# A change to a kernel

A Trainium2 kernel in raw Bass. Each change is traced through the code before it is run; then its result is given, and at the end why.

## The inputs

From the reference program:

~~~python
D_MODEL = 1024
BATCH = 1
SEQ = 512
DEPTH = 1
N_MEM = 256
D_MIX = D_MODEL
D_A = D_MIX // 4
D_B = D_MIX // 4
D_C = D_MIX // 2
H_A = 4
H_B = 4
H_C = 4
DH_A = D_A // H_A
DH_B = D_B // H_B
DH_C = D_C // H_C
CHUNK = 128
CONV_B = 31
CONV_C = 4
CONV_F = 3
N_XHEADS = 4
DH_X = D_MODEL // N_XHEADS
D_FF = ((8 * D_MODEL // 3 + 255) // 256) * 256
D_IN = 2 * D_A + 2 * D_B + 2 * D_C + 2 * H_C
RMS_EPS = 1e-6
LN_EPS = 1e-5
DEPTH_2 = 2
NSA_HEADS = 8
NSA_KV_GROUPS = 2
NSA_HPG = NSA_HEADS // NSA_KV_GROUPS
NSA_HEAD_DIM = 64
NSA_WIDTH = NSA_HEADS * NSA_HEAD_DIM
NSA_KV_WIDTH = NSA_KV_GROUPS * NSA_HEAD_DIM
NSA_N_KV = 6
CMP_BLOCK = 32
CMP_STRIDE = 16
SEL_BLOCK = 64
SEL_TOP_N = 16
WINDOW = 512
NSA_QBLOCK = 64
POOL_WINDOWS = (2, 4, 8, 16)
POOL_GROUPS = len(POOL_WINDOWS)
POOL_WIDTH = D_MODEL - NSA_WIDTH
POOL_GROUP_DIM = POOL_WIDTH // POOL_GROUPS
A_IN = NSA_WIDTH + NSA_N_KV * NSA_KV_WIDTH + 3 * NSA_HEADS + POOL_WIDTH
GLA_HEADS = 4
GLA_KEY_WIDTH = D_MODEL // 2
def setup_inputs(seed=0):
    out = dict(first_inputs(seed))
    for name, value in second_inputs(seed + 1).items():
        if name != "x":
            out[name + "_2"] = value
    return out
def setup_inputs(seed=0):
    import zlib
    import numpy as np
    out = dict(_drawn_inputs(seed))
    spreads = {}
    factors = {'b_igate': 64.0,
     'ln_a_g': 8.0,
     'ln_a_b': 8.0,
     'conv_b_b': 4.263,
     'gn_b_g': 8.0,
     'gn_b_b': 8.0,
     'conv_c_b': 3.972,
     'hn_c_g': 7.498,
     'skip_c': 8.0,
     'norm_x_g': 8.0,
     'norm_mem_g': 8.0,
     'norm_ffn_g': 4.052,
     'conv_f_b': 5.231,
     'a_cmp_pos_2': 7.066,
     'a_cmp_b1_2': 39.956,
     'c_gate_b_2': 5.258}
    for name, (base, spread) in spreads.items():
        noise = np.random.default_rng([zlib.crc32(name.encode()), seed]).standard_normal(out[name].shape)
        drawn = base * np.exp(spread * noise) if base else spread * noise
        out[name] = __import__('jax').numpy.asarray(drawn.astype(out[name].dtype))
    for name, factor in factors.items():
        out[name] = (out[name] * factor).astype(out[name].dtype)
    return out
~~~

## The kernel

This version passes the check below. Parts that the changes do not touch are left out, as marked.

~~~python
from contextlib import ExitStack
import numpy as np
import concourse.bass as bass
from concourse import mybir
F32 = mybir.dt.float32
F32R = mybir.dt.float32r
BF16 = mybir.dt.bfloat16
ACT = mybir.ActivationFunctionType
ALU = mybir.AluOpType
AX = mybir.AxisListType
P = 128
D = 1024
S = 512
# ... lines 14 to 32 left out
START, END = {}, {}
# ... lines 34 to 37 left out
N_TILES = _at
NORMS = ["mix", "mem", "xat", "ffn", "fin", "ln1a", "ln2a", "ln1b", "ln2b"]
LAYER_NORMS = NORMS[5:]
KEPT = ["ln1a", "ln2a", "ln1b"]
LATE = ["xat", "ffn", "fin"]
BEFORE_STAGE = {"mix": "mix_in", "xat": "xq", "ffn": "glu0", "fin": "nsa_in", "ln1a": "mlp_a", "ln2a": "gla_in",
# ... lines 44 to 68 left out
    at, out = 0, {}
# ... lines 70 to 80 left out
def weight_stream(i):
    w_in, w_up, w_down = i["w_in"][0], i["w_up"][0], i["w_down"][0]
    a_in, c_in = i["a_w_in_2"][0], i["c_w_in_2"][0]
    tiles = []
# ... lines 85 to 87 left out
        per = TILE // width
# ... lines 89 to 98 left out
    first = len(tiles)
# ... lines 100 to 103 left out
    memory = tiles[first:]
    for at, tile in zip(K_TILE + V_TILE, memory):
        tiles[first + at] = tile
# ... lines 107 to 158 left out
    for name, (at, n) in where.items():
# ... lines 160 to 220 left out
def memory_map(nc):
    m = {}
    at = 16512
# ... lines 224 to 257 left out
    end = nc.sbuf_usable_end
# ... lines 259 to 264 left out
    assert e <= end, (e, end)
# ... lines 266 to 278 left out
    assert e <= end
# ... lines 280 to 286 left out
    assert e <= end, (e, end)
# ... lines 288 to 293 left out
    e = fill(arena, [("a_g", [S]), ("q_g", [4, S]), ("k_g", [4, S]), ("v_g", [TB, D]), ("gz", [S]), ("gt", [S]),
                     ("gb", [S]), ("decay", [4, 8]), ("ss_g", [TB]), ("rstd_g", [TB])])
    assert e <= end, (e, end)
    fill(y, [("att_g", [2, TB, P]), ("kd_tok", [2, TB, P]), ("kt_g", [4, S])])
# ... lines 298 to 307 left out
        self.misc = ctx.enter_context(nc.psum_tensor("misc", [P, 4, 512], F32))[:]
# ... lines 309 to 320 left out
    def sem(self, name):
        if name not in self.sems:
            self.sems[name] = self.ctx.enter_context(self.nc.semaphore(name))
        return self.sems[name]
# ... lines 325 to 332 left out
class Parts:
    def __init__(self, first, n, rest):
        self.first, self.n, self.rest = first, n, rest
    def __getitem__(self, at):
        rows, k = at
        return self.first[rows, k] if k < self.n else self.rest[rows, k]
class Own:
    def __init__(self, engine, sem, base=0):
        self.engine, self.sem, self.base, self.n = engine, sem, base, 0
# ... lines 342 to 350 left out
def blk(b, n=P):
    return slice(b * n, (b + 1) * n)
def bf(ap):
    return ap.bitcast(F32)
def tensor_program(pr, pe):
    nc, m, acc, misc, sem = pr.nc, pr.m, pr.acc, pr.misc, pr.sem
    mm, turn = nc.tensor.matmul, nc.tensor.transpose
# ... lines 358 to 378 left out
    def opening_of(t0, first_tile, hi, lo, high, ready, before, kc=KC, also=None, ready_before=None):
# ... lines 380 to 394 left out
    def pair_opening(t0, hi, lo, high, ready, before, alone, free, also=None):
# ... lines 396 to 419 left out
    def tokens(t0, width, hi, lo, blocks, ready=None, beside=None, banks=None):
        per = TILE // width
        tiles = KC // per
        for j in range(tiles):
            pe.wait_ge(sem("weights_split"), t0 + j + 1)
            w_hi, w_lo = (m[w][:, (t0 + j) % RING].rearrange("p k n -> p (k n)") for w in ("w_hi", "w_lo"))
            for b in range(blocks):
                per_bank = 512 // width
                first, final = b % per_bank == 0, b % per_bank == per_bank - 1
                if banks is None:
                    if j == 0 and first:
# ... lines 431 to 434 left out
                for i in range(per):
                    k = j * per + i
                    mm(out, hi[:, k, blk(b)], w_hi[:, blk(i, width)], start=k == 0 and first, stop=False)
# ... lines 438 to 447 left out
        before = chunks_before(norm)
# ... lines 449 to 463 left out
    def stage(name, hi, lo, n, at=0, norm=None):
# ... lines 465 to 474 left out
    def sum_features(name, part):
# ... lines 476 to 481 left out
        first = N_TILES if name == LAYER_NORMS[-1] else START[BEFORE_STAGE[name]]
        pe.wait_ge(sem("tile_out"), first)
        mm(misc[:, 0, :], ones, m["h"][:, KC - 1], start=False, stop=True).then_inc(sem("ln_mean"), 1)
        sum_squares(name)
        if first < N_TILES:
            idle_products(4, first % RING)
# ... lines 488 to 532 left out
        bank = pr.values_bank(j // 2)
# ... lines 534 to 612 left out
    for head in range(1, 4):
# ... lines 614 to 703 left out
    def glu_group(g, first=0):
        t0, n, before = START["glu%d" % g], GLU_GROUPS[g], sum(GLU_GROUPS[:g])
        for j in range(first, 2 * n):
# ... lines 707 to 716 left out
    def nsa_tile(j, after=None):
# ... lines 718 to 725 left out
    def compress(first):
        def after(k):
            for at in (first + 2 * k, first + 2 * k + 1):
# ... lines 729 to 797 left out
        bank = misc[:, 2 + tb % 2]
# ... lines 799 to 840 left out
    for g in (2, 3):
        pool_out(g)
    n_values(len(BATCHES) - 1)
    def nsa_opening():
        first = START["nsa_out"]
        slots = [(first + j) % RING for j in range(3)]
        for j in range(3):
            claim(first + j)
        for k in (4, 5, 6, 7, 0, 1, 2, 3):
            if k >= 4:
                pe.wait_ge(sem("pool_high"), k - 3)
            elif k == 0:
                pe.wait_ge(sem("n_y_high"), TB)
            for slot in slots:
                mm(acc[:, slot], m["w_hi"][:, slot, k], y_hi[:, k], start=k == 4, stop=False)
                mm(acc[:, slot], m["w_lo"][:, slot, k], y_hi[:, k], start=False, stop=False)
            if k >= 4:
                pe.wait_ge(sem("n_pool"), k - 3)
            elif k == 0:
                pe.wait_ge(sem("n_y"), TB)
            for slot in slots:
                last = mm(acc[:, slot], m["w_hi"][:, slot, k], y_lo[:, k], start=False, stop=k == 3)
                if k == 3:
                    last.then_inc(sem("tile_done"), 1)
    def normed_stage(name, norm):
        for c in range(3, KC):
            if c == HALF + 1:
                sum_features(norm, 0)
            dense(START[name] + c, (START[name] + c) % RING, y_hi, y_lo)
        sum_features(norm, 1)
    def mlp_group(name, g, norm, high, next_norm=None):
        t0 = g * 16 + START[name]
        opening(t0, START[name], norm)
        for j in range(3, 8):
            dense(t0 + j, (START[name] + j) % RING, x_hi, x_lo)
        opening_of(t0 + 8, START[name] + 8, y_hi, y_lo, high, "tile_out", g * 8, ready_before=t0)
        for c in range(3, KC):
            if next_norm and c == HALF + 1:
                sum_features(next_norm, 0)
            dense(t0 + 8 + c, (START[name] + 8 + c) % RING, y_hi, y_lo)
        if next_norm:
            sum_features(next_norm, 1)
    def mlp(name, norm, high, next_norm):
        with pe.Fori(0, GROUPS - 1) as g:
            mlp_group(name, g, norm, high)
        mlp_group(name, GROUPS - 1, norm, high, next_norm)
    nsa_opening()
    normed_stage("nsa_out", "ln1a")
    mlp("mlp_a", "ln1a", "mlp_a_high", "ln2a")
    stage("gla_in", x_hi, x_lo, 4, norm="ln2a")
    gate_w2 = pr.view("gate_w2").rearrange("p (h n) -> p h n", h=4)
    pe.wait_ge(sem("tile_out"), START["gla_in"] + 1)
    for head in range(4):
        mm(misc[:, head, :], gate_w2[0:16, head], m["a_g"][0:16], start=True, stop=True).then_inc(sem("gla_z"), 1)
        t = START["gla_in"] + 4 + head
        dense(t, t % RING, x_hi, x_lo)
    dense(START["gla_in"] + 8, START["gla_in"] % RING, x_hi, x_lo)
    def r_tile(c, beside=None):
        t = START["gla_in"] + 17 + c
        slot = t % RING
        out = acc[:, 1 - c % 2]
        pe.wait_ge(sem("weights_split"), t + 1)
        pe.wait_ge(sem("tile_out"), START["gla_in"] + (14, 17)[c] if c < 2 else t - 1)
        for k in range(KC):
            mm(out, m["w_hi"][:, slot, k], x_hi[:, k], start=k == 0, stop=False)
            mm(out, m["w_hi"][:, slot, k], x_lo[:, k], start=False, stop=False)
            last = mm(out, m["w_lo"][:, slot, k], x_hi[:, k], start=False, stop=k == KC - 1)
            if k == KC - 1:
                last.then_inc(sem("tile_done"), 1)
            if beside:
                beside(k)
    def gla_scores(head):
        pe.wait_ge(sem("gla_k"), 4)
        if head:
            pe.wait_ge(sem("gla_att"), 2 * head)
            pe.wait_ge(sem("gla_kd"), head)
        for n in range(8):
            last = mm(misc[blk(n % 2, 64), 0, blk(n // 2, 64)], m["kt_g"][:, head, blk(n, 64)],
                      m["q_g"][:, head, blk(n, 64)], start=True, stop=True)
        last.then_inc(sem("gla_scores"), 1)
# ... lines 921 to 938 stand in the diff
        return bank[:, blk(tb % 2, 256)]
    def gla_out(head):
        pe.wait_ge(sem("gla_att"), 2 * head + 2)
        if head == 3:
            pe.wait_ge(sem("gla_kd"), 4)
            pe.wait_ge(sem("gla_state"), 28)
        elif head:
            pe.wait_ge(sem("gla_scaled"), head)
        for tb in range(TB):
            mm(o_bank(head, tb), m["att_g"][:, head % 2, tb], m["v_g"][:, tb, blk(head, 256)], start=tb % 2 == 0, stop=False)
        for tb in range(TB):
            out = o_bank(head, tb)
            for n in (2 * tb, 2 * tb + 1):
                if n:
                    pe.wait_ge(sem("gla_state"), 7 * head + n)
                    last = mm(out[blk(n % 2, 64)], m["q_g"][:, head, blk(n, 64)], m["state"][:, head % 2, n - 1],
                              start=False, stop=tb % 2 == 1)
            last.then_inc(sem("gla_o"), 1)
    def gla_feature(head, e):
        pe.wait_ge(sem("gla_scaled"), head + 1)
        c = 2 * head + e
        if c in (0, 7):
            pe.wait_ge(sem("gla_att"), 8)
        else:
            pe.wait_ge(sem("gla_gained"), c)
        bank = misc[:, c // 7]
        for tb in range(TB):
            last = turn(bank[:, blk(tb)], m["y_tok"][:, tb, blk(e)], ident)
        last.then_inc(sem("gla_y_turned"), 1)
    def feature_beside(head, e, step):
        def beside(k):
            if k == step:
                gla_feature(head, e)
        return beside
# ... lines 973 to 993 stand in the diff
    r_tile(4)
    gla_out(3)
    r_tile(5)
    gla_feature(2, 0)
    r_tile(6, feature_beside(2, 1, 3))
    gla_feature(3, 0)
    r_tile(7, feature_beside(3, 1, 5))
    pe.wait_ge(sem("tile_out"), END["gla_in"] - 1)
    opening_of(START["gla_out"], START["gla_out"], y_hi, y_lo, "gla_high", "gla_y", 0)
    normed_stage("gla_out", "ln1b")
    mlp("mlp_b", "ln1b", "mlp_b_high", "ln2b")
def scalar_program(pr, act):
    nc, m, acc, misc, sem = pr.nc, pr.m, pr.acc, pr.misc, pr.sem
    f = nc.scalar.activation
    z = m["z"]
    own = Own(act, sem("act_step"))
    def out(t, slot, dst, func=ACT.Copy, src=None, **more):
        act.wait_ge(sem("tile_done"), t + 1)
        f(dst, acc[:, slot] if src is None else src, func, **more).then_inc(sem("tile_out"), 1)
    def out_wide(t, last, dst, func=ACT.Copy, src=None):
        act.wait_ge(sem("tile_done"), last + 1)
        f(dst, acc[:, t % RING] if src is None else src, func).then_inc(sem("tile_out"), 1)
    def rsqrt(dst, src, scale, eps, name):
        own.link(f(dst, src, ACT.Ln, bias=eps, scale=scale))
        f(dst, dst, ACT.Exp, scale=-0.5).then_inc(sem(name), 1)
    def square(name, k, src, n=S):
        if k >= 3:
            act.wait_ge(sem("norm_added"), chunks_before(name) + k - 1)
        dst = m["sq"][:, k % 2, 0:n] if k else pr.norm_banks(name, n)[0]
        f(dst, src[:, k], ACT.Square).then_inc(sem("norm_sq"), 1)
    def high_chunks(name, high, keep, chunks=range(KC + 1)):
        before = chunks_before(name)
        for k in chunks:
            if k < KC:
                act.wait_ge(sem("norm_scaled"), scaled_before(name) + k + 1)
                high(k)
            if k and keep:
                act.wait_ge(sem("norm_ready"), before + k)
                keep(k - 1)
    def logs():
        nc.scalar.preload_act_table_set("natural_log_exp_and_others")
    def rms_rstd(name, n=S):
        rstd, summed, _ = pr.norm_banks(name, n)
        act.wait_ge(sem("norm_summed"), NORMS.index(name) + 1)
        rsqrt(rstd, summed, 1.0 / D, RMS_EPS, "norm_rstd")
    def rms_high(name, hi, n=S, chunks=range(KC + 1)):
        banks = pr.norm_banks(name, n)[2]
        def high(k):
            f(hi[:, k], banks[k % 3], ACT.Copy).then_inc(sem("norm_high"), 1)
        high_chunks(name, high, None, chunks)
    def residual_rms(name, t0, gain):
        logs()
        for k in range(KC):
            act.wait_ge(sem("tile_out"), t0 + k + 1)
            if k >= 2:
                act.wait_ge(sem("norm_ready"), chunks_before(name) + k - 1)
            own.link(f(pr.late_bank(k), m["h"][:, k], ACT.Copy, scale=pr.col(gain, k)))
            f(m["x_hi"][:, k], pr.late_bank(k), ACT.Copy).then_inc(sem("norm_high"), 1)
            square(name, k, m["h"])
        act.wait_ge(sem("norm_summed"), NORMS.index(name) + 1)
        rsqrt(m["r_late"], pr.norm_banks(name)[1], 1.0 / D, RMS_EPS, "norm_rstd")
    def residual_ln(name, t0):
        logs()
        i = LAYER_NORMS.index(name)
        for k in range(HALF):
            act.wait_ge(sem("ln_centred"), HALF * i + k + 1)
            square(name, k, m["h"])
        for k in range(HALF, KC):
            act.wait_ge(sem("tile_out"), t0 + k + 1)
            square(name, k, m["h"])
        rstd, _, banks = pr.norm_banks(name)
        act.wait_ge(sem("ln_mean"), 2 * i + 2)
        act.wait_ge(sem("norm_added"), chunks_before(name) + KC - 1)
        f(m["sq"][:, 0], misc[:, 0, :], ACT.Square, scale=1.0 / D).then_inc(sem("ln_mean_sq"), 1)
        act.wait_ge(sem("ln_var"), i + 1)
        rsqrt(rstd, rstd, 1.0, LN_EPS, "norm_rstd")
        bias, at = name[:3] + "_b", KC * (name[3] == "b")
        alpha_b = m["alpha_b"][:, 16 * (name[2] == "2"):]
        def high(k):
            f(m["x_hi"][:, k], banks[k % 3], ACT.Identity, bias=pr.col(bias, at + k)).then_inc(sem("norm_high"), 1)
# ... lines 1074 to 1154 left out
        bank = acc[:, 3]
        f(bank, bank, ACT.Copy, scale=pr.col("hn_c_g", head)).then_inc(sem("cell_gained"), 1)
# ... lines 1157 to 1166 left out
    for head in range(1, 4):
# ... lines 1168 to 1230 left out
        t0, before = START["glu%d" % g], sum(GLU_GROUPS[:g])
# ... lines 1232 to 1352 left out
    def v_out(part):
        t = t0 + 9 + 4 * part
        for b in range(TB):
            if b < TB - 1:
                act.wait_ge(sem("gla_v"), (TB - 1) * part + b + 1)
                f(m["v_g"][:, b, blk(part, 512)], acc[:, (t + b) % RING], ACT.Copy).then_inc(sem("tile_out"), 1)
            else:
                out_wide(t + b, t + 3, m["v_g"][:, b, blk(part, 512)])
# ... lines 1361 to 1377 left out
    def gla_kd(head):
        act.wait_ge(sem("gla_turned"), head + 1)
        if head >= 2:
            act.wait_ge(sem("gla_update"), 7 * head - 7)
        f(m["kd_tok"][:, head % 2], misc[:, 3, :].rearrange("p (b n) -> p b n", b=TB), ACT.Copy).then_inc(sem("gla_kd"), 1)
    def o_bank(head, tb):
        bank = misc[:, 2 + tb // 2] if head == 3 else acc[:, 2 + tb // 2]
# ... lines 1385 to 1396 left out
    gla_kd(0)
    v_out(1)
    r_out(0)
    gla_kd(1)
    r_out(1)
    logs()
    gla_kd(2)
# ... lines 1404 to 1406 left out
    gla_kd(3)
# ... lines 1408 to 1414 left out
    def y_high(first, end):
        act.wait_ge(sem("gla_o"), 16)
        for c in range(first, end):
# ... lines 1418 to 1427 left out
def vector_program(pr, dve):
    nc, m, acc, misc, sem = pr.nc, pr.m, pr.acc, pr.misc, pr.sem
# ... lines 1430 to 1438 left out
        before = chunks_before(name)
# ... lines 1440 to 1448 left out
        before = chunks_before(name)
# ... lines 1450 to 1489 left out
        total, part, sums = m["sum_h"], misc[:, 3, :], misc[:, 0, :]
# ... lines 1491 to 1518 left out
        gain, at = name[:3] + "_g", KC * (name[3] == "b")
# ... lines 1520 to 1535 left out
    def take(t, slot, c, first=None):
        dve.wait_ge(sem("tile_out"), t)
        dve.wait_ge(sem("tile_done"), t + 1)
        if first is not None:
            own.link(v.tensor_tensor(first, acc[:, slot], h[:, c], ALU.add))
# ... lines 1541 to 1550 left out
    def stage_add(name):
        def add(k, first=None):
            t = START[name] + k
            take(t, t % RING, k, first)
# ... lines 1555 to 1580 left out
        before = own.n
# ... lines 1582 to 1592 left out
    li, fr, row = z[0:4, 0], z[0:4, 1], lambda name: m[name][0:4]
# ... lines 1594 to 1607 left out
    for head in range(4):
# ... lines 1609 to 1611 left out
    before = own.n
# ... lines 1613 to 1642 left out
    before = own.n - TB
# ... lines 1644 to 1666 left out
        for sb, bank, at, counted in ((0, misc[:, 0], 0, 1), (1, misc[:, 1], 0, 2), (3, misc[:, 1], 3 * P, 2),
                                      (2, acc[:, 2], 0, 3)):
# ... lines 1669 to 1705 left out
        bank = acc[:, 3]
# ... lines 1707 to 1715 left out
    for head in range(1, 4):
# ... lines 1717 to 1778 left out
        t0, before = START["glu%d" % g], sum(GLU_GROUPS[:g])
# ... lines 1780 to 1928 left out
        for g in range(2):
            for i in range(heads):
                prob = m["p_n"][:, b % 3, g, i * n:(i + 1) * n]
                last = v.tensor_scalar(prob, prob, r[:, g, i:i + 1], None, ALU.mult)
            last.then_inc(sem("n_scaled"), 1)
    def n_low(tb):
        dve.wait_ge(sem("n_y_high"), tb + 1)
        v.tensor_tensor(m["y_lo"][:, 0:4, blk(tb)], misc[:, 2 + tb % 2].rearrange("p (j n) -> p j n", j=4),
                        bf(m["y_hi"][:, 0:4, blk(tb)]), ALU.subtract).then_inc(sem("n_y"), 1)
    pool_low(0)
    n_max(0)
    n_max(1)
    n_scale(0)
    dve.wait_ge(sem("cmp_turned"), 2)
    v.tensor_copy(m["pct"][:, 4:8], misc[:, 2, :].rearrange("p (j n) -> p j n", j=4)).then_inc(sem("cmp_pt"), 1)
    n_scale(1)
    pool_order = [(g, k) for g in (2, 3) for k in range(g + 4)]
    for b in range(len(BATCHES)):
        tb, br, c0, heads = BATCHES[b]
        n = heads * (tb + 1) * P
        if b == 0:
            n_max(2)
            pool_low(1)
        elif b < len(BATCHES) - 1:
            n_scale(b + 1)
        if b + 3 < len(BATCHES):
            n_max(b + 3)
        if b < len(pool_order):
            pool_step(*pool_order[b])
        if b and BATCHES[b - 1][0] < tb:
            n_low(tb - 1)
    for g in (2, 3):
        pool_low(g)
    n_low(TB - 1)
    residual_ln("ln1a", START["nsa_out"], stage_add("nsa_out"))
    def mlp(name, norm):
        def up(g):
            for j in range(8):
                t, slot = g * 16 + (START[name] + j), (START[name] + j) % RING
                dve.wait_ge(sem(name + "_relu"), g * 8 + (j + 1))
                v.tensor_tensor(acc[:, slot], acc[:, slot], z[:, slot], ALU.mult).then_inc(sem(name + "_product"), 1)
                dve.wait_ge(sem(name + "_high"), g * 8 + (j + 1))
                v.tensor_tensor(m["y_lo"][:, j], acc[:, slot], bf(m["y_hi"][:, j]), ALU.subtract)\
                    .then_inc(sem("tile_out"), 1)
        def down(g, c, first=None):
            take(g * 16 + (START[name] + 8 + c), (START[name] + 8 + c) % RING, c, first)
        with dve.Fori(0, GROUPS - 1) as g:
            up(g)
            for c in range(KC):
                down(g, c)
        up(GROUPS - 1)
        residual_ln(norm, START[name] + 16 * (GROUPS - 1) + 8, lambda c, first=None: down(GROUPS - 1, c, first))
    mlp("mlp_a", "ln2a")
    t0 = START["gla_in"]
    gz, gt, gb = m["gz"], m["gt"], m["gb"]
    own.mark(v.memset(m["att_g"], 0.0))
    per_chunk = gb.rearrange("p (n c) -> p n c", c=GLA_CHUNK)
    for head in range(4):
        dve.wait_ge(sem("gla_ln"), head + 1)
        own.link(v.scalar_tensor_tensor(gz, gz, 0.0, gt, ALU.min, ALU.subtract))
        v.tensor_tensor_scan(gb, pr.view("keep"), gz, 0.0, ALU.mult, ALU.add).then_inc(sem("gla_b"), 1)
        dve.wait_ge(sem("gla_exp"), 3 * head + 2)
        own.mark(v.tensor_tensor(m["kt_g"][:, head], m["k_g"][:, head], gt, ALU.mult))
        own.mark(v.scalar_tensor_tensor(m["q_g"][:, head], m["q_g"][:, head], float(P) ** -0.5, gz, ALU.mult, ALU.mult))
        own.settle()
        v.tensor_tensor(gz.rearrange("p (n c) -> p n c", c=GLA_CHUNK),
                        per_chunk[:, :, GLA_CHUNK - 1:].to_broadcast([P, 8, GLA_CHUNK]), per_chunk, ALU.subtract)\
            .then_inc(sem("gla_rest"), 1)
        dve.wait_ge(sem("gla_exp"), 3 * head + 3)
        v.tensor_tensor(m["k_g"][:, head], m["k_g"][:, head], gz, ALU.mult).then_inc(sem("gla_k"), 1)
    def gla_local(head):
        dve.wait_ge(sem("gla_scores"), head + 1)
        if head >= 2:
            dve.wait_ge(sem("gla_o"), 4 * head - 4)
        for odd in range(2):
            rows = blk(odd, 64)
            v.tensor_tensor(m["att_g"][rows, head % 2, :, blk(odd, 64)], misc[rows, 0, 0:256].rearrange("p (b n) -> p b n", b=TB),
                            pr.view("gla01")[rows].unsqueeze(1).to_broadcast([64, TB, GLA_CHUNK]), ALU.mult)\
                .then_inc(sem("gla_att"), 1)
    def gla_states(head, first, end):
        state = m["state"][:, head % 2]
# ... lines 2010 to 2016 stand in the diff
                dve.wait_ge(sem("gla_state"), i)
                v.scalar_tensor_tensor(state[:, n], state[:, n - 1], m["decay"][:, head, n:n + 1], update,
                                       ALU.mult, ALU.add).then_inc(sem("gla_state"), 1)
    def o_bank(head, tb):
        bank = misc[:, 2 + tb // 2] if head == 3 else acc[:, 2 + tb // 2]
        return bank[:, blk(tb % 2, 256)]
    def gla_scale(head):
        dve.wait_ge(sem("gla_rstd"), head + 1)
        if head:
            dve.wait_ge(sem("gla_y_turned"), 2 * head)
        for tb in range(TB):
            last = v.tensor_scalar(m["y_tok"][:, tb], o_bank(head, tb), m["rstd_g"][:, tb:tb + 1], None, ALU.mult)
            if tb < TB - 1:
                own.mark(last)
        last.then_inc(sem("gla_scaled"), 1)
    def gla_gain(c):
        dve.wait_ge(sem("gla_y_turned"), c + 1)
        dve.wait_ge(sem("tile_out"), t0 + 17 + c + 1)
        v.scalar_tensor_tensor(m["r_g"][c], misc[:, c // 7], pr.col("gla_g", c % 2), m["r_g"][c], ALU.mult, ALU.mult)\
            .then_inc(sem("gla_gained"), 1)
    gla_local(0)
    gla_states(0, 0, 7)
    gla_local(1)
    gla_states(1, 0, 7)
    gla_local(2)
    gla_states(2, 0, 2)
    gla_scale(0)
    gla_states(2, 2, 7)
    gla_local(3)
    gla_gain(0)
    gla_states(3, 0, 1)
    gla_gain(1)
    gla_states(3, 1, 2)
    gla_scale(1)
    gla_states(3, 2, 7)
    gla_gain(2)
    gla_gain(3)
    gla_scale(2)
    gla_gain(4)
    gla_gain(5)
    gla_scale(3)
    def y_low(first, end):
        for c in range(first, end):
            dve.wait_ge(sem("gla_high"), c + 1)
            v.tensor_tensor(m["y_lo"][:, c], m["r_g"][c], bf(m["y_hi"][:, c]), ALU.subtract).then_inc(sem("gla_y"), 1)
    y_low(0, 4)
    gla_gain(6)
    y_low(4, 6)
    gla_gain(7)
    y_low(6, KC)
    residual_ln("ln1b", START["gla_out"], stage_add("gla_out"))
    mlp("mlp_b", "ln2b")
def gpsimd_program(pr, pool):
    nc, m, sem = pr.nc, pr.m, pr.sem
    def split(slot, t, turn):
        pool.wait_ge(sem("weights_in%d" % slot), turn * 16)
        if not isinstance(t, int) or t >= RING:
            pool.wait_ge(sem("tile_done"), t - RING + 1)
        pool.sem_inc(sem("tile_claimed"), 1)
        hi = m["w_hi"][:, slot].rearrange("p k n -> p (k n)")
        nc.gpsimd.tensor_scalar(hi, m["raw"][:, slot], 1.0, 0.0, ALU.mult, ALU.add).then_inc(sem("weights_high"), 1)
        pool.wait_ge(sem("weights_high"), t + 1)
        nc.gpsimd.tensor_tensor(m["w_lo"][:, slot].rearrange("p k n -> p (k n)"), m["raw"][:, slot], bf(hi),
                                ALU.subtract).then_inc(sem("weights_split"), 1)
    for slot in range(RING):
        split(slot, slot, 1)
    with pool.Fori(1, N_TILES // RING) as r:
        for slot in range(RING):
            split(slot, r * RING + slot, r + 1)
    for slot in range(N_TILES % RING):
        split(slot, N_TILES // RING * RING + slot, N_TILES // RING + 1)
def sync_program(pr, sp):
    m, sem, dram = pr.m, pr.sem, pr.dram
    for half in range(2):
        k = blk(half, HALF)
        sp.dma_start(m["h"][:, k], dram["x"][:, k]).then_inc(sem("x_in%d" % half), 16)
    rounds = N_TILES // RING
    stream = dram["weights"][0:rounds * RING].rearrange("(r j) p n -> r j p n", j=RING)
    for slot in range(RING):
        sp.dma_start(m["raw"][:, slot], dram["weights"][slot]).then_inc(sem("weights_in%d" % slot), 16)
# ... lines 2097 to 2150 left out
~~~

## The check

Each version is built for the chip and then run in the instruction-level simulator with its race detector on. The run must end, and the outputs must be finite and agree with the reference within bounds. A version can fail by a data race, a semaphore race, a deadlock, NaN or inf, wrong values, a read of memory that it has not written, or a refusal by the build. The simulator fills memory that was never written with NaN and refuses most reads of bytes that still belong to an earlier tile.

## Change 1, to the kernel above

~~~diff
--- before.py
+++ after.py
@@ -921,18 +921,18 @@
         for tb in range(TB):
             last = turn(misc[:, 3, blk(tb)], m["k_g"][:, head, blk(tb)], ident)
         last.then_inc(sem("gla_turned"), 1)
-    def gla_updates(head):
+    def gla_updates(head, first, end):
+        pe.wait_ge(sem("gla_kd"), head + 1)
+        for n in range(first, end):
+            i = 7 * head + n
+            if i >= 4:
+                pe.wait_ge(sem("gla_state"), i - 3)
+            mm(misc[:, 1 + i % 4 // 2, blk(i % 2, 256)], m["kd_tok"][blk(n % 2, 64), head % 2, n // 2],
+               m["v_g"][blk(n % 2, 64), n // 2, blk(head, 256)], start=True, stop=True).then_inc(sem("gla_update"), 1)
+    def first_updates(head):
         def beside(k):
-            if k % 2 == 0:
-                return
-            if k == 1:
-                pe.wait_ge(sem("gla_kd"), head + 1)
-            for n in range(k - 1, min(k + 1, 7)):
-                i = 7 * head + n
-                if i >= 2:
-                    pe.wait_ge(sem("gla_state"), i - 1)
-                mm(misc[:, 1 + i % 2, 0:256], m["kd_tok"][blk(n % 2, 64), head % 2, n // 2],
-                   m["v_g"][blk(n % 2, 64), n // 2, blk(head, 256)], start=True, stop=True).then_inc(sem("gla_update"), 1)
+            if k == 3:
+                gla_updates(head, 0, 4)
         return beside
     def o_bank(head, tb):
         bank = misc[:, 2 + tb // 2] if head == 3 else acc[:, 2 + tb // 2]
@@ -973,21 +973,24 @@
     tokens(START["gla_in"] + 9, 512, x_hi, x_lo, TB, "gla_v")
     gla_scores(0)
     tokens(START["gla_in"] + 13, 512, x_hi, x_lo, TB, "gla_v")
-    r_tile(0, gla_updates(0))
+    r_tile(0, first_updates(0))
+    gla_updates(0, 4, 7)
     gla_scores(1)
-    r_tile(1, gla_updates(1))
+    r_tile(1, first_updates(1))
+    gla_updates(1, 4, 7)
     gla_out(0)
     gla_scores(2)
-    r_tile(2, gla_updates(2))
+    r_tile(2, first_updates(2))
+    gla_updates(2, 4, 7)
     gla_scores(3)
     gla_out(1)
     gla_feature(0, 0)
-    last_updates = gla_updates(3)
     def updates_and_feature(k):
-        if k == 2:
+        if k == 3:
+            gla_updates(3, 0, 4)
             gla_feature(0, 1)
-        last_updates(k)
     r_tile(3, updates_and_feature)
+    gla_updates(3, 4, 7)
     gla_feature(1, 0)
     gla_out(2)
     gla_feature(1, 1)
@@ -2010,7 +2013,7 @@
         for n in range(first, end):
             i = 7 * head + n
             dve.wait_ge(sem("gla_update"), i + 1)
-            update = misc[:, 1 + i % 2, 0:256]
+            update = misc[:, 1 + i % 4 // 2, blk(i % 2, 256)]
             if n == 0:
                 v.tensor_copy(state[:, 0], update).then_inc(sem("gla_state"), 1)
             else:
~~~

### Trace

1. The hunks, in order.
   - Hunk 1, tensor queue. `gla_updates(head)` becomes a direct loop over `first..end`. It waits on `gla_kd` once per call, and its slot wait changes from `i - 1` (from i = 2) to `i - 3` (from i = 4). The destination changes from `misc[:, 1 + i % 2, 0:256]` to `misc[:, 1 + i % 4 // 2, blk(i % 2, 256)]`. `first_updates` issues updates 0..3 at k = 3 of an `r_tile`.
   - Hunk 2, tensor queue. Updates 4..6 of each head follow the `r_tile`. `gla_feature(0, 1)` moves from k = 2 to k = 3 of `r_tile(3)`, after four updates.
   - Hunk 3, vector queue. `gla_states` reads the new destination.

2. Index and shape. `i % 4 // 2` parses as `(i % 4) // 2`.
   - i = 0 gives bank 1, columns 0:256. i = 1 gives bank 1, 256:512. i = 2 gives bank 2, 0:256. i = 3 gives bank 2, 256:512. i = 4 returns to bank 1, 0:256.
   - i = 13 gives bank 1, 256:512, and i = 27 gives bank 2, 256:512.
   - Each output is 256 fp32 columns, inside one 2 KiB bank. The reader uses the same expression with the same `i = 7 * head + n`, so addresses agree. The output covers 128 partitions, which is all four quadrants.

3. Is a slot overwritten before its own data is consumed? Update i needs update i - 4 read. State j increments `gla_state` to j + 1, so `pe.wait_ge(sem("gla_state"), i - 3)` covers states 0..i-4. For i = 4 the wait is 1, for i = 13 it is 10, and for i = 27 it is 24. The exact 1 KiB slots are protected in each case.

4. Does `start=True` on the second half destroy the first? The Trainium skill's PSUM page says the first matmul's flag clears written bits over the bank and leaves the data alone. Each update is a single product with `start=True, stop=True`, so no partial sum depends on those bits. The values survive.

5. Is the whole bank free of the vector engine when the tensor engine writes it? Take head 0, i = 0 and 1.
   - The tensor queue waits for `gla_kd` 1, then issues update 0 into bank 1, 0:256, with `.then_inc(sem("gla_update"), 1)`. Update 1 follows into bank 1, 256:512. Since i < 4 there is no `gla_state` wait between them.
   - The vector queue in `gla_states(0, 0, 7)` is released at `gla_update` 1, because `i + 1` is 1. It then runs `v.tensor_copy(state[:, 0], update)`, reading bank 1, 0:256. The wait line itself is at the hunk's edge and left out, but a stronger wait would have to name update 2. The context lines and the `gla_update` counts show one update counted per state.
   - The released copy and product 1 touch the same bank and the same quadrants, with neither waiting for the other. The columns are disjoint, but the Trainium skill's PSUM page says a different address in the same bank and quadrant still collides, between a TensorE write and a VectorE read.

6. The exact position of that unprinted vector wait deserves a test that does not need it. Take a reuse trip, i = 4, in `gla_updates(0, 4, 7)`.
   - The product waits `gla_state >= 1`, so state 0 is finished. State 1 may be running, and it reads update 1 in bank 1, 256:512. Product 4 writes bank 1, 0:256, in the same bank and quadrants.
   - For state 1 to be finished, the wait would have to be 2. It is `i - 3` = 1.
   - A middle trip, i = 12 (bank 1, 0:256), waits for 9. State 9 reads update 9, and 9 % 4 = 1 puts it in bank 1, 256:512. It is still permitted to run.
   - The last even trip, i = 26 (bank 2, 0:256), waits for 23. State 23 reads update 23, which is bank 2, 256:512.
   - Every even i from 4 on thus leaves the neighbour half's reader unordered. This rests only on printed lines.

7. Could some other wait close it? Between updates inside one call there is only the `gla_state` wait. `gla_kd` orders the scalar copy and not the vector read. Before the change, i waited for `i - 1`, which freed the only occupant of its bank, update i - 2. The old pair of banks therefore kept the engines apart, and the new packing drops that property.

8. Deadlock, head by head.
   - Updates 4..6 wait for states 1..3, which depend on `gla_scores` 1, issued earlier.
   - Updates 7..10 wait up to 7, all of head 0. Updates 11..13 wait 8..10, behind `gla_local(1)`, whose scores precede `r_tile(1)`.
   - Updates 18..20 wait 15..17. State count 17 comes after `gla_scale(0)`, which needs `gla_rstd` 1, and `gla_out(0)` is already issued. The scalar lines producing it are left out.
   - Updates 21..24 wait 18..21, all from head 2. `gla_feature(0, 1)` then waits `gla_gained` 1, from `gla_gain(0)`, whose turn was issued before `r_tile(3)`.
   - Updates 25..27 wait 22..24. Count 23 needs `gla_gain(1)` with `gla_y_turned` 2, issued in `r_tile(3)`; count 24 needs `gla_scale(1)`, behind `gla_out(1)`. No cycle appears.

9. State and token buffers. `gla_states(2, ...)` rewrites `state[:, 0]` only after update 14, which follows `gla_out(0)` on the tensor queue, and matmuls complete in order. Head 3 similarly follows `gla_out(1)`. `kd_tok` reuse waits `7 * head - 7`, which is 7 for head 2 and 14 for head 3, so all products of two heads earlier are counted.

10. Other users of banks 1 and 2. `gla_out(3)` writes bank 2 after `gla_state` 28, and `gla_feature(3, 1)` writes bank 1 later still on the same queue. Both follow every update read.

11. Weighing. Slot data, bits, progress and buffer reuse hold up. The fault is ordering by bank: products at i = 1 and at even i from 4 may write a bank while the vector engine reads its other half. The opening case is very likely to overlap in time, since the second product follows straight behind the first. The forecast is a PSUM bank conflict, reported as a data race before any value is compared.

Verdict before the run: it fails with a data race (chance of passing: 10 in 100).

### Result

The version failed with a data race.

~~~text
PsumBankConflict: PSUM bank conflict (core 0): PE WRITE(misc) and the earlier PE WRITE(misc) both use PSUM bank 5, partitions 0-31, and nothing orders them: the earlier instruction is PE instruction #6361 and engine PE is only synchronized with PE instructions through #6330. PSUM collision: two Tensor Engine matmuls from different row tiles (stationary operands at SBUF partitions 0 and 64, tiling mode 64x128) write the same PSUM bank quadrant (partitions 0-127 and 0-127) without ordering. The PE array runs different row tiles of one tiling mode concurrently; on trn2 this is NRT error 1004 (PSUM_COLLISION) at 4 or more fp32 columns per matmul and silently wrong sums at 1-2 columns.
Prior Instruction I-10968 :  PE Matmult wait:S[gla_kd]>=1 out=[dt.float32@misc_set+512:[[2048, 128], [1, 256]]] in=[dt.float32@v_g_133_set:[[4096, 64], [1, 256]], dt.float32@kd_tok_141_set:[[1024, 64], [1, 128]]] start_tensor_calc=True stop_tensor_calc=True tile_size=(64, 128) tile_position=(0, 0)  update:S[gla_update]++1
Current Instruction I-10969 :  PE Matmult out=[dt.float32@misc_set+768:[[2048, 128], [1, 256]]] in=[dt.float32@v_g_133_set+262144:[[4096, 64], [1, 256]], dt.float32@kd_tok_141_set+65536:[[1024, 64], [1, 128]]] start_tensor_calc=True stop_tensor_calc=True tile_size=(64, 128) tile_position=(64, 0)  update:S[gla_update]++1
~~~

## Trying a fix

The message names two tensor writes: I-10968, stationary `kd_tok` at partition 0, into `misc_set+512`, and I-10969, at partition 64, into `misc_set+768`. They are updates 0 and 1 of head 0: `blk(n % 2, 64)` alternates the row tile, while `1 + i % 4 // 2` puts both in bank 1 of `misc`. Their wait-free pair is the first conflict. Steps 5 and 6 hold as a second one: a product writes half a bank while a state reads the other half. A repair must give each row tile its own bank and separate writes from reads. Bank `1 + n % 2`, half `n // 2 % 2`, does the first in every head. Strict batches do the second: states wait for update 7 * head + 4 or + 7, products for every state of the previous batch.

~~~diff
--- before.py
+++ after.py
@@ -924,9 +924,8 @@
     def gla_updates(head, first, end):
         pe.wait_ge(sem("gla_kd"), head + 1)
+        if head or first:
+            pe.wait_ge(sem("gla_state"), 7 * head + first)
         for n in range(first, end):
-            i = 7 * head + n
-            if i >= 4:
-                pe.wait_ge(sem("gla_state"), i - 3)
-            mm(misc[:, 1 + i % 4 // 2, blk(i % 2, 256)], m["kd_tok"][blk(n % 2, 64), head % 2, n // 2],
+            mm(misc[:, 1 + n % 2, blk(n // 2 % 2, 256)], m["kd_tok"][blk(n % 2, 64), head % 2, n // 2],
                m["v_g"][blk(n % 2, 64), n // 2, blk(head, 256)], start=True, stop=True).then_inc(sem("gla_update"), 1)
     def first_updates(head):
@@ -2013,6 +2012,6 @@
         for n in range(first, end):
             i = 7 * head + n
-            dve.wait_ge(sem("gla_update"), i + 1)
-            update = misc[:, 1 + i % 4 // 2, blk(i % 2, 256)]
+            dve.wait_ge(sem("gla_update"), 7 * head + (4 if n < 4 else 7))
+            update = misc[:, 1 + n % 2, blk(n // 2 % 2, 256)]
             if n == 0:
                 v.tensor_copy(state[:, 0], update).then_inc(sem("gla_state"), 1)
~~~

Even n stays on row tile 0 and bank 1, odd n on row tile 64 and bank 2. No product of a batch starts before the previous batch is read, and no state reads before its batch is written. The new risk is a cycle, but a batch waits only for states 7 * head or 7 * head + 4, and the original kernel waited for at least as many no later in its queue. The four slots still suffice, so a pass is likely. Chance of passing: 90 in 100.

The patched version passed the check.

The run confirms that the two parts of the patch, the new banks and the batch waits, pass together; neither part was tested alone, and the patched version was not run on a chip. The patch cures the fault and keeps the four slots, but gives up overlap inside a batch: state 0 now also waits for products 1 and 3, which use the other bank. The forecast's "a batch waits only for states" is false: each call also waits `gla_kd`. The vector waits rose too, from `i + 1`, except at n = 3 and n = 6, where they are the same. They close no cycle, because each call makes its waits before its first product and none of them names a state of its own batch. "A repair must give each row tile its own bank" is stricter than the rule: a wait between the two products would also order them.

## Why change 1 failed

The deciding rule is in the message and in the Trainium skill's PSUM page: different row tiles of one tiling mode must not write one bank quadrant unordered. Disjoint columns do not help. The second conflict has its own rule, from the same page: a VectorE read and a TensorE write may not use one bank and quadrant at once.

In the passing kernel `1 + i % 2` put neighbours in different banks, and the `i - 1` wait followed the read of update i - 2 before its bank was reused.

A chip would be harmed: the page measured error 1004 for such writes at 4 or more columns, and here there are 256.

The trace in hindsight. The class was reached by another pair: steps 5 to 7 blamed a vector read against a tensor write, while the message names two tensor writes from different row tiles. No step asked whether products 0 and 1 may collide with each other.

Step 5 is false in "at the hunk's edge and left out", and step 6 in "that unprinted vector wait": the hunk prints `dve.wait_ge(sem("gla_update"), i + 1)`. That line confirms the second fault by the code. Step 11's list, "at i = 1 and at even i from 4", is short: product 3 has no state wait while state 2 may read bank 2, and product 5 waits for 2, so state 4 may be reading bank 1. It is also too wide, as is step 6's "Every even i from 4 on": `gla_feature(0, 0)` waits `gla_att` 8, which follows every head 2 state on the vector queue, so state 19 has finished before product 22 writes bank 2. Step 8's "wait for states 1..3" gives the `gla_state` counts; by step 3's numbering the states are 0..2.

The patched version closes this second fault as well. No run shows it separately. Step 8 leaned on left-out scalar lines for `gla_rstd`.

To carry over. When matmuls whose operands fill only some of the array's rows share a PSUM bank, check the start partition of each operand as well as the columns: products from different row tiles of one tiling mode that write the same quadrant need different banks, or a wait or an explicit drain between them. Then check separately that no vector or scalar access to the same bank and quadrant can overlap the writes.
